# A change to a kernel

A Trainium2 kernel in raw Bass. Each change is traced through the code before it is run; then its result is given, and at the end why.

## The inputs

From the reference program:

~~~python
D_MODEL = 2048
BATCH = 1
SEQ = 512
DEPTH = 1
HEAD_DIM = 64
ATTN_GROUPS = ((128, 1), (512, 4), (2048, 16))
N_ATTN_GROUPS = len(ATTN_GROUPS)
ATTN_HEADS_PER_GROUP = 8
ATTN_HEADS = N_ATTN_GROUPS * ATTN_HEADS_PER_GROUP
ATTN_WIDTH = ATTN_HEADS * HEAD_DIM
ATTN_OUT_WIDTH = ATTN_HEADS_PER_GROUP * HEAD_DIM
ALIBI_MAX_BIAS = 8.0
RWKV_HEADS = 16
RWKV_WIDTH = RWKV_HEADS * HEAD_DIM
DECAY_LORA = 64
ICLR_LORA = 64
GATE_LORA = 160
N_DIRS = 2
N_BRANCHES = 2
RWKV_IN_WIDTH = 3 * RWKV_WIDTH + DECAY_LORA + ICLR_LORA + GATE_LORA
IN_WIDTH = 3 * ATTN_WIDTH + RWKV_IN_WIDTH + N_BRANCHES * D_MODEL
FFN_HIDDEN = -(-8 * D_MODEL // (3 * 256)) * 256
RMS_EPS = 1e-6
GN_EPS = 64e-5
L2_EPS = 1e-12
NEG_INF = -1e30
kernel_name = 'hybrid_dilated_attn_rwkv7_swiglu'
_drawn_inputs = setup_inputs
def setup_inputs(seed: int = 0) -> dict:
    key = jax.random.key(seed)
    ks = jax.random.split(key, 26)
    f32 = jnp.float32
    def nrm(k, shape, scale):
        return jax.random.normal(k, shape, f32) * scale
    L, C = DEPTH, RWKV_WIDTH
    ramp = jnp.linspace(-6.0, -1.0, C, dtype=f32)
    return {
        'x': nrm(ks[0], (BATCH, SEQ, D_MODEL), 1.0),
        'norm1_w': 1.0 + nrm(ks[1], (L, D_MODEL), 0.05),
        'w_in': nrm(ks[2], (L, D_MODEL, IN_WIDTH), D_MODEL ** -0.5),
        'b_gate': nrm(ks[3], (L, N_BRANCHES, D_MODEL), 0.1),
        'q_norm_w': 1.0 + nrm(ks[4], (L, HEAD_DIM), 0.05),
        'k_norm_w': 1.0 + nrm(ks[5], (L, HEAD_DIM), 0.05),
        'shift_mu_prev': jax.random.uniform(ks[6], (L, RWKV_IN_WIDTH), f32, 0.0, 0.5),
        'shift_mu_next': jax.random.uniform(ks[7], (L, RWKV_IN_WIDTH), f32, 0.0, 0.5),
        'decay_w0': ramp + nrm(ks[8], (L, N_DIRS, C), 0.1),
        'decay_w2': nrm(ks[9], (L, N_DIRS, DECAY_LORA, C), 0.5 * DECAY_LORA ** -0.5),
        'iclr_a0': nrm(ks[10], (L, N_DIRS, C), 0.1),
        'iclr_a2': nrm(ks[11], (L, N_DIRS, ICLR_LORA, C), 0.5 * ICLR_LORA ** -0.5),
        'gate_g2': nrm(ks[12], (L, GATE_LORA, C), GATE_LORA ** -0.5),
        'k_k': 0.85 + nrm(ks[13], (L, C), 0.05),
        'k_a': 1.0 + nrm(ks[14], (L, C), 0.05),
        'r_k': nrm(ks[15], (L, RWKV_HEADS, HEAD_DIM), 0.1),
        'ln_x_w': 1.0 + nrm(ks[16], (L, C), 0.05),
        'ln_x_b': nrm(ks[17], (L, C), 0.02),
        'w_branch_attn': nrm(ks[18], (L, ATTN_OUT_WIDTH, D_MODEL), ATTN_OUT_WIDTH ** -0.5),
        'w_branch_rwkv': nrm(ks[19], (L, C, D_MODEL), C ** -0.5),
        'w_out': nrm(ks[20], (L, D_MODEL, D_MODEL), D_MODEL ** -0.5),
        'norm2_w': 1.0 + nrm(ks[21], (L, D_MODEL), 0.05),
        'w_ffn_gate': nrm(ks[22], (L, D_MODEL, FFN_HIDDEN), D_MODEL ** -0.5),
        'w_ffn_up': nrm(ks[23], (L, D_MODEL, FFN_HIDDEN), D_MODEL ** -0.5),
        'w_ffn_down': nrm(ks[24], (L, FFN_HIDDEN, D_MODEL), FFN_HIDDEN ** -0.5),
    }
def setup_inputs(seed=0):
    import zlib
    import numpy as np
    out = dict(_drawn_inputs(seed))
    spreads = {}
    factors = {'b_gate': 4.112,
     'q_norm_w': 8.0,
     'k_norm_w': 8.0,
     'decay_w2': 4.689,
     'iclr_a0': 4.052,
     'k_k': 4.098,
     'k_a': 2.991,
     'ln_x_w': 3.573,
     'ln_x_b': 8.0}
    for name, (base, spread) in spreads.items():
        noise = np.random.default_rng([zlib.crc32(name.encode()), seed]).standard_normal(out[name].shape)
        drawn = base * np.exp(spread * noise) if base else spread * noise
        out[name] = __import__('jax').numpy.asarray(drawn.astype(out[name].dtype))
    for name, factor in factors.items():
        out[name] = (out[name] * factor).astype(out[name].dtype)
    return out
~~~

## The kernel

This version passes the check below. Parts that the changes do not touch are left out, as marked.

~~~python
from contextlib import ExitStack
import numpy as np
import concourse.bass as bass
from concourse import mybir
F32 = mybir.dt.float32
F32R = mybir.dt.float32r
ALU = mybir.AluOpType
ACT = mybir.ActivationFunctionType
AX = mybir.AxisListType
P = 128
SEQ, D_MODEL = 512, 2048
TT = SEQ // P
# ... lines 13 to 51 left out
def two_faced(nc, ctx, name, shape):
    with nc.sbuf_tensor(name + "_rounded", shape, F32R) as rounded:
        pass
    return rounded, ctx.enter_context(nc.sbuf_tensor(name + "_plain", shape, F32))
def weight_stream(nc, ctx, g, tag=""):
    g.w_raw = [ctx.enter_context(nc.sbuf_tensor(f"w_raw{s}{tag}", [P, KD, P], F32)) for s in range(2)]
    g.w_hi = [ctx.enter_context(nc.sbuf_tensor(f"w_hi{s}{tag}", [P, KD, P], F32R)) for s in range(2)]
    g.w_lo = [ctx.enter_context(nc.sbuf_tensor(f"w_lo{s}{tag}", [P, KD, P], F32R)) for s in range(2)]
# ... lines 60 to 62 left out
    g.w_used = nc.alloc_semaphore(f"w_used{tag}")
    g.out_ready = nc.alloc_semaphore(f"out_ready{tag}")
    g.out_stored = [nc.alloc_semaphore(f"out_stored{s}{tag}") for s in range(2)]
class Step:
    def __init__(self, c, it=0, per=0, outer=0, outer_per=0, loads=0):
        self.c, self.it, self.per, self.outer, self.outer_per = c, it, per, outer, outer_per
        self.slot, self.loads = c % 2, loads
    def count(self, back=0):
        return self.outer * self.outer_per + self.it * self.per + (self.c - back + 1)
    def slot_count(self, back=0):
        return (self.outer * (8 * self.outer_per) + self.it * (8 * self.per)
                + 16 * ((self.c - back) // 2 + 1 + self.loads))
def load_slab(sp, g, n, parts):
    if n.c >= 2:
        sp.wait_ge(g.w_lo_ready, n.count(2))
    at = 0
    for i, (k, view) in enumerate(parts):
        ins = sp.dma_start(g.w_raw[n.slot][:, at:at + k, :], view)
        ins.then_inc(g.w_landed[n.slot], 16)
        at += k
def split_hi(act, g, n, k, dmas=None):
# ... lines 84 to 86 left out
    act.copy(g.w_hi[n.slot][:, 0:k, :], g.w_raw[n.slot][:, 0:k, :]).then_inc(g.w_hi_ready, 1)
def split_lo(pool, g, n, k):
# ... lines 89 to 91 left out
    pool.tensor_tensor(g.w_lo[n.slot][:, 0:k, :], g.w_raw[n.slot][:, 0:k, :],
                       g.w_hi[n.slot][:, 0:k, :].bitcast(F32), ALU.subtract).then_inc(g.w_lo_ready, 1)
def products(pe, g, n, ks, bank, hi, lo, start=True, stop=True):
    ins = None
    for j, (kw, ka) in enumerate(ks):
        wh, wl = g.w_hi[n.slot][:, kw, :], g.w_lo[n.slot][:, kw, :]
        pe.matmul(bank, wl, hi[:, ka, :], start=start and j == 0, stop=False)
        pe.matmul(bank, wh, lo[:, ka, :], start=False, stop=False)
        ins = pe.matmul(bank, wh, hi[:, ka, :], start=False, stop=stop and j == len(ks) - 1)
    return ins
def param(g, name, i=0, n=1):
    at = PARAMS[name][0] + i
    return g.params[:, at:at + n]
def phase_setup(nc, g, a, xt):
    with ExitStack() as ctx:
# ... lines 107 to 153 left out
        with nc.Block() as block:
# ... lines 155 to 227 left out
            def _(dve):
# ... lines 229 to 255 left out
                for k in range(KD):
# ... lines 257 to 259 left out
                    dve.tensor_tensor(g.h_lo[:, k, :], h_f32[:, k % 2, :], g.h_hi[:, k, :].bitcast(F32),
                                      ALU.subtract).then_inc(hl_ready, 1)
def phase_project(nc, g, a, zt):
# ... lines 263 to 274 left out
    with ExitStack() as ctx:
# ... lines 276 to 307 left out
        with nc.Block() as block:
# ... lines 309 to 408 left out
            def _(pe):
# ... lines 410 to 416 left out
                for j, (row, kind, z, p) in enumerate(lora_jobs):
                    if j >= 2:
                        pe.wait_ge(l_ev, j - 1)
                    o, c = lbank[j % 2][:, :], slice(p * P, (p + 1) * P)
# ... lines 421 to 423 left out
                    else:
                        r = slice(0, 64) if kind == "w" else slice(64, 128)
# ... lines 426 to 451 left out
            def _(dve):
                def shift(src, dst, ti, rows=P, it=None):
                    def pr(name):
                        if it is None:
                            return param(g, name, ti)[0:rows, :]
                        return g.params[0:rows, bass.ds(it * UN + (PARAMS[name][0] + ti), 1)]
# ... lines 458 to 460 left out
                    cnt = (lambda k: base + k) if it is None else (lambda k: it * (2 * UN) + (base + k))
# ... lines 462 to 505 left out
                def turn(base, i, kind, norms, w, tile, first=False):
                    for j in range(UN):
                        st = Step(base + j, i, UN)
                        drain(st, first and j < 2)
                        if kind != "norm":
# ... lines 511 to 518 left out
                            else:
                                shift(raw[st.slot], out[st.slot], tile + j, it=i).then_inc(g.out_ready, 1)
# ... lines 521 to 536 left out
NQ = 4
# ... lines 538 to 542 left out
NGATE = 32
KH = KD // 2
RAW_RING, HI_RING = 5, 4
HS = SEQ // 2
PE_SLOT = (("x1", "u"), ("ab", "v"), ("lx", "u"), ("ak", "v"), ("x3", "u"), ("ta", "v"), ("tb", "v"), ("qg", "u"),
           ("tk", "v"), ("tv", "v"), ("yh", "u"), ("akv", "v"), ("ts", "u"))
GATE_TILES = {"ab": 2, "ak": 2, "tb": 3, "tv": 2, "akv": 3, "ts": 4}
DVE_SLOT = (("ab", "v"), ("xadd", "u"), ("ak", "v"), ("decays", "w"), ("qg", "u"), ("operands", "w"), ("state", "u"))
# ... lines 551 to 559 left out
def has_stage(name, n):
    if not 0 <= n < NUNIT:
        return False
    return name not in ("ts", "st", "state") or (n // 2) % NCH < NCH - 1
# ... lines 564 to 568 left out
            if has_stage(name, n):
                c += 1
                counts[name, n] = c
    return counts
PE_AT, DVE_AT, ACT_AT = (slot_counts(s) for s in (PE_SLOT, DVE_SLOT, ACT_SLOT))
def scan_masks(pool, g, made_masks):
    c = [0]
    def count(ins):
        ins.then_inc(made_masks, 1)
        c[0] += 1
    count(pool.memset(g.seg[:, :], 1.0))
    count(pool.memset(g.order[:, :, :], 1.0))
    pool.wait_ge(made_masks, c[0])
    sv = g.seg[:, :].rearrange("p (q c) -> p q c", c=CH)
    count(pool.affine_select(out=sv, in_=sv, compare_op=ALU.not_equal, fill=0.0, base=0,
                             pattern=[[0, NQ], [1, CH]], channel_multiplier=0))
    count(pool.tensor_tensor(g.eyes[:, :], g.ident[:, 0:CH], g.ident[:, CH:2 * CH], ALU.add))
    for j, op in enumerate((ALU.is_gt, ALU.is_ge)):
        count(pool.affine_select(out=g.order[:, j, :], in_=g.order[:, j, :], compare_op=op, fill=0.0, base=CH,
                                 pattern=[[1, CH]], channel_multiplier=-1))
    pool.wait_ge(made_masks, c[0])
    for j, op in enumerate((ALU.is_gt, ALU.is_ge)):
        count(pool.affine_select(out=g.order[0:CH, j, :], in_=g.order[0:CH, j, :], compare_op=op, fill=0.0, base=0,
                                 pattern=[[1, CH]], channel_multiplier=-1))
def phase_scan(nc, g, a, zt, yt, nb, yb):
    w_in = a["w_in"].rearrange("l (k p) n -> (l p) k n", p=P)
    with ExitStack() as ctx:
        sb = lambda n, s, d=F32: ctx.enter_context(nc.sbuf_tensor(n, s, d))
        sem = nc.alloc_semaphore
        S2 = range(2)
        bank = [ctx.enter_context(nc.psum_tensor(f"sbank{b}", [P, NQ, P], F32)) for b in range(6)]
        gbank = [ctx.enter_context(nc.psum_tensor(f"gbank{b}", [P, SEQ], F32)) for b in range(2)]
        r_in, k_in, kk_in, sw_in, ic_in, v_in = (sb(n, [P, NQ, CH]) for n in ("r_in", "k_in", "kk_in", "sw_in", "ic_in", "v_in"))
        cum, ex, e_inv, b0 = (sb(n, [P, NQ, CH]) for n in ("cum", "ex", "e_inv", "b0"))
        e_in, e_ex = sw_in, ex
        a_bd, b_bd, k_bd, v_bd, ak_bd = (sb(n, [P, NQ, P]) for n in ("a_bd", "b_bd", "k_bd", "v_bd", "ak_bd"))
        n_sb = sb("n_sb", [P, NQ, CH])
        y_sb = sb("y_sb", [P, NQ, CH])
        x1, w_bd, u_bd, qg = (sb(n, [P, NQ, P]) for n in ("x1", "w_bd", "u_bd", "qg"))
        state = [sb(f"state{s}", [P, NQ, P]) for s in S2]
        xar = [sb(f"xar{i}", [P, NQ, 3 * CH]) for i in range(NSET)]
        rb, rk, v_t = ([sb(f"{n}{i}", [P, NQ, P]) for i in range(NSET)] for n in ("rb", "rk", "v_t"))
        low = [sb(f"low{s}", [P, NQ, P]) for s in S2]
        g_end = [sb(f"g_end{i}", [P, NQ]) for i in range(NSET + 1)]
        d_bd = [sb(f"d_bd{i}", [P, NQ, P]) for i in range(2)]
        both_blocks = sb("blocks", [2 * HALF, HALF, HALF])
        blocks = [both_blocks[HALF * i:HALF * i + HALF, :, :] for i in range(2)]
        both_steps = sb("inv_step", [2 * HALF, 256])
        w_lo, w_raw = two_faced(nc, ctx, "gate_w", [P, RAW_RING * KH, P])
        w_hi = sb("gate_w_hi", [P, HI_RING * KH, P], F32R)
        gate = [sb(f"gate{i}", [P, SEQ]) for i in range(2)]
        b_in, bonus = sb("b_in", [P, 5, HS]), sb("bonus", [P, HS])
        made, taken_dve, taken_act = sem("scan_made"), sem("scan_taken_dve"), sem("scan_taken_act")
        zeroed, prep_chain, prep_ready = sem("scan_zeroed"), sem("prep_chain"), sem("prep_ready")
        landed, n_stored, y_stored = sem("in_landed"), sem("n_stored"), sem("y_stored")
        n_landed = [sem(f"n_landed{i}") for i in range(2)]
        inverted, inv_chain = sem("inverted"), sem("inv_chain")
        inv_stored = [sem(f"inv_stored{i}") for i in range(2)]
        d_landed = [sem(f"d_landed{i}") for i in range(2)]
        w_landed = [sem(f"gate_w_landed{i}") for i in range(RAW_RING)]
        hi_ready, lo_ready, w_used, gate_taken = sem("gate_hi_ready"), sem("gate_lo_ready"), sem("gate_w_used"), sem("gate_taken")
        gate_stored = [sem(f"gate_stored{i}") for i in range(2)]
        b_landed, b_chain, b_summed, b_ready, b_stored = (sem(n) for n in ("b_landed", "b_chain", "b_summed", "b_ready", "b_stored"))
        N_ZERO = 5 + 2 + 2 + 2
        def place(n):
            it, s = divmod(n, 2)
            h, i = divmod(it, NCH)
            return s, h, (i * CH if s == 0 else SEQ - CH - i * CH)
        def ordered(t, s):
            return t[:, :, ::-1] if s else t[:, :, :]
        def by_scan(t, s):
            return t[:, ::-1, :] if s else t[:, :, :]
        def raw_half(t, h):
            return t[:, (h % RAW_RING) * KH:(h % RAW_RING + 1) * KH, :]
        def hi_half(h):
            return w_hi[:, (h % HI_RING) * KH:(h % HI_RING + 1) * KH, :]
        with nc.Block() as block:
            @block.gpsimd
            def _(pool):
                for t in (a_bd, b_bd, k_bd, v_bd, ak_bd, w_bd, u_bd, *d_bd):
# ... lines 649 to 654 stand in the diff
                    pool.wait_ge(n_landed[it % 2], 64 * (it // 2 + 1))
                    done = it * 61
                    pool.memset(m[:, :, :].rearrange("p i t -> p (i t)")[:, 0:HALF * HALF:HALF + 1], 1.0).then_inc(inv_chain, 1)
                    done += 1
                    for j in range(HALF - 2, 0, -1):
                        n = HALF - 1 - j
                        shape = [HALF, j, n]
                        st = step[:, 0:j * n].rearrange("p (i t) -> p i t", t=n)
                        pool.tensor_tensor(st, m[:, 0:j, j:j + 1].broadcast_to(shape), m[:, j:j + 1, j + 1:HALF].broadcast_to(shape),
                                           ALU.mult).then_inc(inv_chain, 1)
                        pool.wait_ge(inv_chain, done + 1)
# ... lines 666 to 671 stand in the diff
                def load(n):
                    s, h, at = place(n)
                    rows = lambda base: zt[base + h * (NQ * P):base + (h + 1) * (NQ * P), at:at + CH].rearrange("(q p) c -> p q c", p=P)
                    for dst, base in ((sw_in, ROW_SW + s * RW), (kk_in, ROW_KK), (ic_in, ROW_IC + s * RW), (k_in, ROW_RKV + RW),
                                      (r_in, ROW_RKV), (v_in, ROW_RKV + 2 * RW)):
                        sp.dma_start(dst[:, :, :], rows(base)).then_inc(landed, 16)
                def weights(h):
                    if h >= RAW_RING:
                        sp.wait_ge(w_used, h - RAW_RING + 1)
                    c, k = h // 2, (h % 2) * KH
                    sp.dma_start(raw_half(w_raw, h), w_in[:, k:k + KH, COL_GATES + c * P:COL_GATES + (c + 1) * P]).then_inc(w_landed[h % RAW_RING], 16)
                def bonus_rows(b, row):
                    return zt[row + (b // 2) * P:row + (b // 2 + 1) * P, (b % 2) * HS:(b % 2 + 1) * HS]
                weights(0)
                load(0)
                for h in range(1, 4):
                    weights(h)
                for slot in SLOTS:
                    u, v, w = (unit_at(slot, x) for x in "uvw")
                    c = slab_in(slot)
                    if 2 * c + 4 < 2 * NGATE:
                        weights(2 * c + 4)
                    if 0 <= v < NUNIT:
                        it, s = divmod(v, 2)
                        sp.wait_ge(taken_dve, DVE_AT["ab", v])
                        sp.dma_start(nb[it % 4, s].rearrange("q p t -> p q t"), n_sb[:, :, :]).then_inc(n_stored, 16)
                        if s == 1:
                            sp.wait_ge(n_stored, 16 * (v + 1))
                            if it >= 2:
                                sp.wait_ge(inv_stored[it % 2], 16 * (it // 2))
                            for z in S2:
                                src = nb[it % 4, z].rearrange("q (e i) t -> (q e) i t", e=2)
                                for hb in range(2):
                                    at = 8 * (2 * hb + z)
                                    sp.dma_start(blocks[it % 2][at:at + 8, :, :],
                                                 src[:, hb * HALF:(hb + 1) * HALF, hb * HALF:(hb + 1) * HALF]).then_inc(n_landed[it % 2], 16)
                    if 1 <= c <= NGATE:
                        sp.wait_ge(gate_taken, c)
                        sp.dma_start(zt[ROW_MIX + (c - 1) * P:ROW_MIX + c * P, :], gate[(c - 1) % 2][:, :]).then_inc(gate_stored[(c - 1) % 2], 16)
                    if slot % 2 and 0 <= slot + 1 < NUNIT:
                        it = (slot + 1) // 2
                        sp.wait_ge(inverted, it + 1)
                        sp.dma_start(yb[it % 2], blocks[it % 2][:, :, :].rearrange("p i t -> p (i t)")).then_inc(inv_stored[it % 2], 16)
                        sp.wait_ge(inv_stored[it % 2], 16 * (it // 2 + 1))
                        for s in S2:
                            n = 2 * it + s
                            if n >= 2:
                                sp.wait_ge(made, PE_AT["x3", n - 2])
                            else:
                                sp.wait_ge(zeroed, N_ZERO)
                            for hb in range(2):
                                src = yb[it % 2, 8 * (2 * hb + s):8 * (2 * hb + s) + 8, :].rearrange("(q e) (i t) -> e i q t", e=2, t=HALF)
                                for e in range(2):
                                    at = CH * e + HALF * hb
                                    sp.dma_start(d_bd[s][at:at + HALF, :, at:at + HALF], src[e]).then_inc(d_landed[s], 16)
                            for e in range(2):
                                at = CH * e
                                sp.dma_start(low[s][at:at + HALF, :, at + HALF:at + CH],
                                             nb[it % 4, s, :, at:at + HALF, HALF:CH].rearrange("q i t -> i q t")).then_inc(d_landed[s], 16)
                    if 2 * c + 5 < 2 * NGATE:
                        weights(2 * c + 5)
                    if 0 <= w < NUNIT - 1:
                        sp.wait_ge(taken_dve, DVE_AT["operands", w])
                        load(w + 1)
                    if 0 <= u < NUNIT:
                        s, h, at = place(u)
                        sp.wait_ge(taken_act, ACT_AT["y", u])
                        sp.dma_start(yt[s, h * NQ * P:(h + 1) * NQ * P, at:at + CH].rearrange("(q p) c -> p q c", p=P),
                                     y_sb[:, :, :]).then_inc(y_stored, 16)
                    if c % 2 == 0:
                        b = c // 2
                        if 1 <= b <= 2 * NPAIR:
                            sp.wait_ge(b_ready, b)
                            sp.dma_start(bonus_rows(b - 1, ROW_BONUS), bonus[:, :]).then_inc(b_stored, 16)
                        if b < 2 * NPAIR:
                            for i, row in enumerate((ROW_RKV, ROW_RKV + RW, ROW_RKV + 2 * RW, ROW_IC, ROW_IC + RW)):
                                sp.dma_start(b_in[:, i, :], bonus_rows(b, row)).then_inc(b_landed, 16)
                sp.wait_ge(y_stored, 16 * NUNIT)
                sp.wait_ge(b_stored, 16 * 2 * NPAIR)
                for i in range(2):
                    sp.wait_ge(gate_stored[i], 16 * (NGATE // 2))
            @block.scalar
            def _(act):
                def compact(dst, src, sem_taken):
                    act.copy(dst[0:CH, :, :], src[0:CH, :, 0:CH])
                    act.copy(dst[CH:P, :, :], src[CH:P, :, CH:P]).then_inc(sem_taken, 1)
                def spread(dst, src, sem_taken):
                    act.copy(dst[0:CH, :, 0:CH], src[0:CH, :, :])
                    act.copy(dst[CH:P, :, CH:P], src[CH:P, :, :]).then_inc(sem_taken, 1)
                def high(h):
                    if h < 2 * NGATE:
                        act.wait_ge(w_landed[h % RAW_RING], 16 * (h // RAW_RING + 1))
                        if h >= HI_RING:
                            act.wait_ge(w_used, h - HI_RING + 1)
                        act.copy(hi_half(h), raw_half(w_raw, h)).then_inc(hi_ready, 1)
                for h in range(3):
                    high(h)
                for slot in SLOTS:
                    c = slab_in(slot)
                    if 1 <= c <= NGATE:
                        act.wait_ge(w_used, 2 * c)
                        if c >= 3:
                            act.wait_ge(gate_stored[(c - 1) % 2], 16 * ((c - 1) // 2))
                        act.copy(gate[(c - 1) % 2][:, :], gbank[(c - 1) % 2][:, :]).then_inc(gate_taken, 1)
                    for name, which in ACT_SLOT:
                        n = unit_at(slot, which)
                        if name == "tk":
                            high(2 * c + 3)
                        if not has_stage(name, n):
                            continue
                        s, st = n % 2, n % NSET
                        if name == "x1":
                            act.wait_ge(made, PE_AT["x1", n])
                            act.copy(x1[:, :, :], bank[0][:, :, :]).then_inc(taken_act, 1)
                        elif name == "ta":
                            act.wait_ge(made, PE_AT["ta", n])
                            compact(xar[st][:, :, CH:P], bank[4], taken_act)
                        elif name == "tb":
                            act.wait_ge(made, PE_AT["tb", n])
                            compact(rb[st][:, :, CH:P], bank[5], taken_act)
                        elif name == "wx":
                            act.wait_ge(made, PE_AT["x3", n])
                            spread(w_bd, bank[0][:, :, CH:P], taken_act)
                        elif name == "ux":
                            spread(u_bd, bank[0][:, :, 0:CH], taken_act)
                        elif name == "tk":
                            act.wait_ge(made, PE_AT["tk", n])
                            compact(rk[st][:, :, CH:P], bank[1], taken_act)
                        elif name == "tv":
                            act.wait_ge(made, PE_AT["tv", n])
                            act.copy(v_t[st][:, :, :], bank[4][:, :, :]).then_inc(taken_act, 1)
                        elif name == "exps":
                            act.wait_ge(taken_dve, DVE_AT["decays", n])
                            act.activation(g_end[n % (NSET + 1)][:, :], by_scan(cum, s)[:, :, CH - 1], ACT.Exp, scale=-DECAY_SCALE)
                            act.activation(e_in[:, :, :], cum[:, :, :], ACT.Exp, scale=-DECAY_SCALE)
                            act.activation(e_ex[:, :, :], ex[:, :, :], ACT.Exp, scale=-DECAY_SCALE)
                            act.activation(e_inv[:, :, :], cum[:, :, :], ACT.Exp, scale=DECAY_SCALE).then_inc(taken_act, 1)
                        elif name == "akv":
                            act.wait_ge(made, PE_AT["akv", n])
                            compact(xar[st][:, :, 0:CH], bank[3], taken_act)
                        elif name == "y":
                            act.wait_ge(made, PE_AT["yh", n])
                            if n >= 1:
                                act.wait_ge(y_stored, 16 * n)
                            act.copy(ordered(y_sb, s), bank[0][:, :, 0:CH]).then_inc(taken_act, 1)
                        elif name == "st":
                            spread(w_bd, bank[0][:, :, CH:P], taken_act)
                    high(2 * c + 4)
            @block.vector
            def _(dve):
                dve.wait_ge(zeroed, N_ZERO)
# ... lines 823 to 837 stand in the diff
                    dve.wait_ge(b_landed, 80 * (b + 1))
                    dve.tensor_tensor(b_in[:, 3, :], b_in[:, 3, :], b_in[:, 4, :], ALU.add).then_inc(b_chain, 1)
                    dve.wait_ge(b_chain, 4 * b + 1)
                    dve.tensor_scalar(b_in[:, 3, :], b_in[:, 3, :], -2.0, par("k_a"), ALU.add, ALU.mult).then_inc(b_chain, 1)
                    dve.wait_ge(b_chain, 4 * b + 2)
                    dve.scalar_tensor_tensor(out=b_in[:, 3, :], in0=b_in[:, 3, :], scalar=2.0, in1=b_in[:, 1, :],
                                             op0=ALU.add, op1=ALU.mult).then_inc(b_chain, 1)
                    dve.wait_ge(b_chain, 4 * b + 3)
                    dve.scalar_tensor_tensor(out=b_in[:, 0, :], in0=b_in[:, 0, :], scalar=par("r_k"), in1=b_in[:, 3, :],
                                             op0=ALU.mult, op1=ALU.mult).then_inc(b_chain, 1)
                def bonus_out(b):
                    dve.wait_ge(b_summed, b + 1)
# ... lines 850 to 871 stand in the diff
                        h = n // (2 * NCH)
                        if name == "ab":
                            dve.wait_ge(made, PE_AT["ab", n])
                            if n >= 1:
                                dve.wait_ge(n_stored, 16 * n)
                            dve.tensor_tensor(n_sb[:, :, :], bank[1][:, :, 0:CH], strict, ALU.mult)
                            dve.tensor_tensor(rb[st][:, :, 0:CH], bank[1][:, :, CH:P], within, ALU.mult).then_inc(taken_dve, 1)
                        elif name == "xadd":
                            dve.wait_ge(made, PE_AT["lx", n])
                            dve.tensor_tensor(xar[st][:, :, 0:P], xar[st][:, :, 0:P], bank[2][:, :, :], ALU.add).then_inc(taken_dve, 1)
                        elif name == "ak":
                            dve.wait_ge(made, PE_AT["ak", n])
                            for e in range(2):
                                r = slice(CH * e, CH * e + CH)
                                dve.tensor_tensor(ak_bd[r, :, r], bank[3][r, :, 0:CH], strict[r], ALU.mult)
                            dve.tensor_tensor(rk[st][:, :, 0:CH], bank[3][:, :, CH:P], within, ALU.mult).then_inc(taken_dve, 1)
                        elif name == "decays":
                            links = 4 * n
                            dve.wait_ge(landed, 96 * (n + 1))
                            flat = lambda t: t[:, :, :].rearrange("p q c -> p (q c)")
                            sw = flat(sw_in)[:, ::-1] if s else flat(sw_in)
                            dve.tensor_tensor_scan(flat(cum), g.seg[:, :], sw, 0.0, ALU.mult, ALU.add).then_inc(prep_chain, 1)
                            dve.tensor_tensor(b0[:, :, :], kk_in[:, :, :], ic_in[:, :, :], ALU.mult).then_inc(prep_chain, 1)
                            ka = param(g, "k_a", h * NQ, NQ).unsqueeze(2).broadcast_to([P, NQ, CH])
                            dve.wait_ge(prep_chain, links + 2)
                            dve.tensor_tensor(flat(ex), flat(cum), sw, ALU.subtract).then_inc(taken_dve, 1)
                            dve.scalar_tensor_tensor(out=ic_in[:, :, :], in0=ic_in[:, :, :], scalar=-1.0, in1=ka,
                                                     op0=ALU.add, op1=ALU.mult).then_inc(prep_chain, 1)
                            dve.wait_ge(prep_chain, links + 3)
                            dve.scalar_tensor_tensor(out=k_in[:, :, :], in0=ic_in[:, :, :], scalar=1.0, in1=k_in[:, :, :],
                                                     op0=ALU.add, op1=ALU.mult).then_inc(prep_chain, 1)
                        elif name == "qg":
                            dve.wait_ge(made, PE_AT["qg", n])
                            dve.tensor_tensor(qg[:, :, 0:CH], xar[st][:, :, P:3 * CH], bank[2][:, :, 0:CH], ALU.add)
                            dve.tensor_tensor(qg[:, :, CH:P], eyes, bank[2][:, :, CH:P], ALU.add).then_inc(taken_dve, 1)
                        elif name == "operands":
                            dve.wait_ge(taken_act, ACT_AT["exps", n])
                            dve.wait_ge(prep_chain, 4 * n + 4)
                            if n >= 1:
                                dve.wait_ge(made, PE_AT["tv", n - 1])
                            if n >= NSET:
                                dve.wait_ge(taken_dve, DVE_AT["qg", n - NSET])
                            t = xar[st]
                            dve.scalar_tensor_tensor(out=t[:, :, CH:P], in0=ordered(kk_in, s), scalar=-1.0, in1=by_scan(e_ex, s),
                                                     op0=ALU.mult, op1=ALU.mult).then_inc(prep_ready, 1)
                            dve.tensor_tensor(t[:, :, P:3 * CH], ordered(r_in, s), by_scan(e_in, s), ALU.mult)
                            for e in range(2):
                                r = slice(CH * e, CH * e + CH)
                                dve.tensor_tensor(b_bd[r, :, r], ordered(b0, s)[r], by_scan(e_inv, s)[r], ALU.mult)
                                dve.tensor_tensor(k_bd[r, :, r], ordered(k_in, s)[r], by_scan(e_inv, s)[r], ALU.mult)
                                dve.tensor_copy(v_bd[r, :, r], ordered(v_in, s)[r])
                            dve.wait_ge(prep_ready, n + 1)
                            for e in range(2):
                                r = slice(CH * e, CH * e + CH)
                                ins = dve.tensor_copy(a_bd[r, :, r], t[r, :, CH:P])
                            ins.then_inc(taken_dve, 1)
                        elif name == "state":
                            dve.wait_ge(made, PE_AT["ts", n])
                            ge = g_end[n % (NSET + 1)][:, :].unsqueeze(2).broadcast_to([P, NQ, P])
                            dve.tensor_tensor(state[s][:, :, :], bank[5][:, :, :], ge, ALU.mult).then_inc(taken_dve, 1)
                    if bonus_in(c) is not None:
                        bonus_out(bonus_in(c))
            @block.tensor
            def _(pe):
                Q = range(NQ)
                def gate_tile(c, k):
                    h, kk = 2 * c + k // KH, k % KH
                    if k == 0:
                        if c >= 2:
                            pe.wait_ge(gate_taken, c - 1)
                            if c % 2 == 0:
                                pe.wait_ge(b_ready, c // 2)
                    if kk == 0:
                        pe.wait_ge(lo_ready, h + 1)
                    wh, wl, o = hi_half(h)[:, kk, :], raw_half(w_lo, h)[:, kk, :], gbank[c % 2][:, :]
                    pe.matmul(o, wl, g.h_hi[:, k, :], start=k == 0, stop=False)
                    pe.matmul(o, wh, g.h_lo[:, k, :], start=False, stop=False)
                    ins = pe.matmul(o, wh, g.h_hi[:, k, :], start=False, stop=k == KD - 1)
                    if kk == KH - 1:
                        ins.then_inc(w_used, 1)
                def stage(name, n, s, st):
# ... lines 953 to 959 left out
                    elif name == "ab":
                        pe.wait_ge(taken_dve, DVE_AT["operands", n])
# ... lines 962 to 965 left out
                    elif name == "lx":
                        pe.wait_ge(taken_act, ACT_AT["x1", n])
                        if n >= 1:
                            pe.wait_ge(taken_dve, DVE_AT["qg", n - 1])
# ... lines 970 to 985 left out
                    elif name == "tb":
                        before = [x for x in (n - AHEAD - 1, n - AHEAD - 2) if has_stage("state", x)]
                        if n >= 1:
                            pe.wait_ge(taken_act, ACT_AT["tb", n - 1])
                        if before:
                            pe.wait_ge(taken_dve, DVE_AT["state", before[0]])
                        for q in Q:
                            ins = pe.transpose(bank[5][:, q, :], b_bd[:, q, :], g.ident[:, :])
                    elif name == "qg":
# ... lines 995 to 1005 left out
                    elif name == "yh":
                        first = (n // 2) % NCH == 0
                        pe.wait_ge(taken_act, ACT_AT["ux", n])
                        pe.wait_ge(taken_dve, DVE_AT["qg", n])
                        if not first:
                            pe.wait_ge(taken_dve, DVE_AT["state", n - 2])
                        for q in Q:
# ... lines 1013 to 1015 left out
                            if not first:
                                ins = pe.matmul(o, state[s][:, q, :], qg[:, q, :], start=False, stop=True)
# ... lines 1018 to 1022 left out
                    elif name == "ts":
# ... lines 1024 to 1026 left out
                        elif n >= 1 and has_stage("state", n - 1):
                            pe.wait_ge(taken_dve, DVE_AT["state", n - 1])
# ... lines 1029 to 1031 left out
                for slot in SLOTS:
                    c, k = slab_in(slot), 0
                    for name, which in PE_SLOT:
# ... lines 1035 to 1037 left out
                        if c < NGATE:
# ... lines 1039 to 1041 left out
                        if name == "akv" and bonus_in(c) is not None:
                            b = bonus_in(c)
                            pe.wait_ge(b_chain, 4 * b + 4)
                            pe.wait_ge(gate_taken, min(c, NGATE))
# ... lines 1046 to 1053 left out
def phase_attention(nc, g, zt, oat):
# ... lines 1055 to 1057 left out
    with ExitStack() as ctx:
# ... lines 1059 to 1090 left out
        with nc.Block() as block:
# ... lines 1092 to 1133 left out
            def _(pe):
                pe.wait_ge(consts, 17)
                with pe.Fori(0, NP) as j:
# ... lines 1137 to 1145 left out
                    def scores(u):
                        gr, e = U[u]
                        r = slice(64 * e, 64 * e + 64)
# ... lines 1149 to 1159 left out
                    def weighted(u):
# ... lines 1161 to 1171 left out
                        for t in range(4):
                            for b in range(nb):
                                vi = vstarts(0).index(windows(t) + b * P) if gr == 0 else t
# ... lines 1175 to 1211 left out
            def _(dve):
# ... lines 1213 to 1217 left out
                with dve.Fori(0, NP) as j:
# ... lines 1219 to 1235 left out
                    def file(u):
# ... lines 1237 to 1240 left out
                        r = slice(64 * e, 64 * e + 64)
# ... lines 1242 to 1254 left out
def phase_combine(nc, ctx, g, oat, mx_all, dn_all, u_all, sel, sc_ps, pt_ps, pv_ps, vt_ps):
# ... lines 1256 to 1274 left out
    with nc.Block() as block:
# ... lines 1276 to 1303 left out
        def _(dve):
# ... lines 1305 to 1318 left out
            for gr in range(3):
                dve.tensor_tensor(m_row[gr][:, :], m_row[gr][:, :], m_top[:, :], ALU.subtract).then_inc(m_sub, 1)
# ... lines 1321 to 1340 left out
def phase_output(nc, g, a, zt, yt, xt, oat, out):
# ... lines 1342 to 1352 left out
    with ExitStack() as ctx:
# ... lines 1354 to 1401 left out
        with nc.Block() as block:
# ... lines 1403 to 1637 left out
            def _(pool):
# ... lines 1639 to 1650 left out
                for k in range(KA):
                    pool.wait_ge(oa_high, k + 1)
                    pool.tensor_tensor(g.oa_lo[:, k, :], oa_f[:, k, :], g.oa_hi[:, k, :].bitcast(F32), ALU.subtract).then_inc(oa_ready, 1)
                for m in range(10):
                    split_lo(pool, g, Step(m), KA)
                for p in range(NP):
                    pool.wait_ge(ohi_ready, p + 1)
                    pool.tensor_tensor(g.or_lo[:, p, :], go[p % 2], g.or_hi[:, p, :].bitcast(F32), ALU.subtract).then_inc(olo_ready, 1)
                    split_lo(pool, g, Step(10 + p), KA if 10 + p < SB else KB)
                def low_merged(m, j):
                    pool.wait_ge(mhi_ready, m + 1)
                    pool.tensor_tensor(one(act_lo[:, bass.ds(m, 1), :]), merged[j], one(act_hi[:, bass.ds(m, 1), :].bitcast(F32)),
                                       ALU.subtract).then_inc(mlo_ready, 1)
# ... lines 1664 to 1694 left out
            def _(dve):
# ... lines 1696 to 1757 left out
                def low(k):
                    dve.wait_ge(h2hi_ready, k + 1)
                    dve.scalar_tensor_tensor(out=act_lo[:, k, :], in0=x2[:, k, :], scalar=param(g, "norm2", k),
                                             in1=act_hi[:, k, :].bitcast(F32), op0=ALU.mult, op1=ALU.subtract).then_inc(h2lo_ready, 1)
# ... lines 1762 to 1781 left out
                with dve.Fori(0, NBLK) as b:
                    with dve.Fori(0, HB) as i:
# ... lines 1784 to 1795 left out
                        dve.tensor_tensor(one(hid_lo[:, bass.ds(i, 1), :]), act_f, one(hid_hi[:, bass.ds(i, 1), :].bitcast(F32)),
                                          ALU.subtract).then_inc(hlo_ready, 1)
# ... lines 1798 to 1860 left out
~~~

## The check

Each version is built for the chip and then run in the instruction-level simulator with its race detector on. The run must end, and the outputs must be finite and agree with the reference within bounds. A version can fail by a data race, a semaphore race, a deadlock, NaN or inf, wrong values, a read of memory that it has not written, or a refusal by the build. The simulator fills memory that was never written with NaN and refuses most reads of bytes that still belong to an earlier tile.

## Change 1, to the kernel above

~~~diff
--- before.py
+++ after.py
@@ -649,6 +649,13 @@
                     pool.memset(t[:, :, :], 0.0).then_inc(zeroed, 1)
                 for t in low:
                     pool.memset(t[:, :, :], 0.0).then_inc(zeroed, 1)
+                def low_half(h):
+                    if h < 2 * NGATE:
+                        pool.wait_ge(hi_ready, h + 1)
+                        pool.tensor_tensor(raw_half(w_lo, h), raw_half(w_raw, h), hi_half(h).bitcast(F32), ALU.subtract).then_inc(lo_ready, 1)
+                        pool.wait_ge(lo_ready, h + 1)
+                for h in range(6):
+                    low_half(h)
                 for it in range(NUNIT // 2):
                     m = blocks[it % 2]
                     step = both_steps[HALF * (it % 2):HALF * (it % 2) + HALF, :]
@@ -666,6 +673,8 @@
                         pool.tensor_tensor(m[:, 0:j, j + 1:HALF], m[:, 0:j, j + 1:HALF], st, ALU.add).then_inc(inv_chain, 1)
                         done += 2
                         pool.wait_ge(inv_chain, done)
+                        if n in (4, 11, 18, 25):
+                            low_half(4 * it + 6 + (4, 11, 18, 25).index(n))
                     pool.engine_nop().then_inc(inverted, 1)
             @block.sync
             def _(sp):
@@ -823,15 +832,6 @@
                 strict = g.order[:, 0:1, :].broadcast_to([P, NQ, CH])
                 within = g.order[:, 1:2, :].broadcast_to([P, NQ, CH])
                 eyes = g.eyes[:, :].unsqueeze(1).broadcast_to([P, NQ, CH])
-                def low_part(h, q):
-                    if h >= 2 * NGATE:
-                        return
-                    if q == 0:
-                        dve.wait_ge(hi_ready, h + 1)
-                    r = slice(q * (KH // 2), (q + 1) * (KH // 2))
-                    ins = dve.tensor_tensor(raw_half(w_lo, h)[:, r, :], raw_half(w_raw, h)[:, r, :], hi_half(h)[:, r, :].bitcast(F32), ALU.subtract)
-                    if q == 1:
-                        ins.then_inc(lo_ready, 1)
                 def bonus_terms(b):
                     def par(name):
                         return param(g, name, b // 2)
@@ -850,22 +850,12 @@
                     if b >= 1:
                         dve.wait_ge(b_stored, 16 * b)
                     dve.tensor_tensor(bonus[:, :], b_in[:, 2, :], gbank[0][:, 0:HS], ALU.mult).then_inc(b_ready, 1)
-                for h in range(2):
-                    for q in range(2):
-                        low_part(h, q)
                 for slot in SLOTS:
                     c = slab_in(slot)
-                    low_part(2 * c + 2, 0)
                     for name, which in DVE_SLOT:
                         n = unit_at(slot, which)
                         if name == "decays" and bonus_in(c) is not None:
                             bonus_terms(bonus_in(c))
-                        if name == "qg":
-                            low_part(2 * c + 2, 1)
-                        if name == "operands":
-                            low_part(2 * c + 3, 0)
-                        if name == "state":
-                            low_part(2 * c + 3, 1)
                         if not has_stage(name, n):
                             continue
                         s, st = n % 2, n % NSET
~~~

### Trace

1. The diff, in order.
- Hunk 1 (gpsimd): adds `low_half(h)`. It waits on `hi_ready`, reads `w_raw` and `w_hi`, writes `w_lo`, increments `lo_ready` and waits on it. It is called for h = 0..5 before the inversions.
- Hunk 2 (gpsimd): adds `low_half(4 * it + 6 + idx)` inside the inversion, at n = 4, 11, 18, 25.
- Hunk 3 (vector): removes `low_part`, with its wait on `hi_ready` and its increment of `lo_ready`.
- Hunk 4 (vector): removes all calls of it, for halves 0, 1 and for 2c+2, 2c+3 per slot.

2. Is every half made exactly once and in order? HALF is 32 because `done = it * 61` equals one memset plus 30 pairs, j = 30..1. So n = HALF-1-j runs 1..30 and meets all of 4, 11, 18, 25. With 8 chunks (512/64), 2 directions and 2 head halves, NUNIT is 32 and `it` runs 0..15. Trip 0 gives halves 6..9, trip 7 gives 34..37, trip 14 gives 62, 63 and then 64, 65, which `if h < 2 * NGATE` drops. Trip 15 gives none. Halves 0..63 come out in order, so `lo_ready` is h+1 after half h, the value `pe.wait_ge(lo_ready, h + 1)` asks for.

3. Do the added instructions upset `inv_chain`? `low_half` increments only `lo_ready`. It stands after `pool.wait_ge(inv_chain, done)`, so all earlier inversion steps are complete, and the next step's count is unchanged. Nothing in it touches `m` or `step`. Its own wait on `lo_ready` completes it before the next Pool instruction. `N_ZERO` = 11 still matches 9 + 2 memsets, all before it.

4. Operands: [128, 8, 128] in SBUF, F32 minus an F32 bitcast, into F32R. This is the form `split_lo` already issues on `pool`, and no PSUM operand is involved, which the Trainium skill's GPSIMD page forbids. Output and first input are the two faces of one allocation, at identical offsets with 4-byte elements, so each element replaces itself.

5. Who orders the bytes? Raw half h is landed by SP; ACT waits for `w_landed` and copies to `w_hi`, with `.then_inc(hi_ready, 1)` on the copy. Pool waits `hi_ready >= h+1`, so ACT's read of raw is finished before Pool overwrites it. PE waits for `lo_ready`, and its last tile increments `w_used`. SP's `weights(h)` waits `w_used >= h-4`, meaning half h-5 is consumed, the previous tenant of the 5-slot ring. `high(h)` waits `w_used >= h-3`, meaning half h-4 is consumed, the tenant of the 4-slot ring. PE's consumption follows Pool's completion in both cases. Closed by `ins.then_inc(w_used, 1)`.

6. Semaphore races: `lo_ready` has one incrementer, Pool, and `hi_ready` one, ACT. Pool waits after each of its own increments. No wait can be met by a different engine's increment.

7. Startup deadlock? Pool sits in halves 0..5 before inversion 0. Halves 0..2 need `high(0..2)`, done before ACT's slots. Half 3 needs `high(3)` at c = 0, "tk". Half 4 needs `high(4)` at the end of c = 0, which needs `w_used >= 1`: PE using half 0, already available. Half 5 needs `high(5)` at c = 1, `w_used >= 2`, and `weights(5)`, issued by SP in c = 0 after `w_used >= 1`. None of these needs an inversion. The finished inversion 0 is first wanted by SP's `inverted` wait at slot -1.

8. Steady state. `slab_in`, `unit_at` and AHEAD are left out. Printed lines imply much: `load(0)` precedes the loop and each slot issues `load(w + 1)`, so w = 0 in the first slot; `weights(0..3)` then `weights(2 * c + 4)` put c = 0 there. `tb` looks back to state n-AHEAD-1, so v = u + AHEAD, and operands of v come one slot earlier, so w = v + 1. Hence c = w = slot + AHEAD + 1.

9. Inversion `it` gets its data when v = 2it+1, at c = 2it+2. PE first needs its first low half, 4it+6, at c = 2it+3. At c = 2it+2 PE needs halves 4it+4 and 4it+5, which come from inversion it-1; for it = 0 those are 4 and 5, in the preloaded six. So no gate tile blocks the `ab` that feeds its own inversion. Trip 7: landed at c = 16, PE at c = 16 needs 32, 33 from trip 6, and at c = 17 needs 34, from trip 7 at n = 4. Last: trip 14 lands at c = 30 and supplies 62, 63 for c = 31.

10. Does an inversion wait for a half that cannot arrive? Inversion it-1 ends with half 4it+5. `high(4it+5)` is ACT at c = 2it+1, "tk", needing `w_used >= 4it+2`, that is slab 2it started on its second half and finished it. Its `weights` is issued by SP at c = 2it by the `2 * c + 5` line, after the `inverted` wait of a slot if that slot has one. SP wants inversion it-1 at slot 2it-3, so c = 2it-2+AHEAD. With AHEAD of 3 or more this lies past c = 2it, so the DMA is already issued. With AHEAD = 2 it would be the same slot and a cycle.

11. What is AHEAD? With AHEAD = 2 the data of `it` would land and be awaited in one slot, leaving no time for 61 Pool steps. With 3, inversion it-1 is stored at c = 2it+1, before `it` lands at 2it+2, so one `blocks` buffer would do. The double buffering (`blocks[it % 2]`, the guard `if it >= 2`) fits 4. The definition itself is not printed; the evidence favours a value where step 10 closes.

12. SP with AHEAD = 4, c = 2it+2: `weights(4it+8)` waits `w_used >= 4it+4`, slab 2it+1, fed by inversion it-1. Then the n stores go out, then the wait for inversion it-1, whose last needs (half 4it+5) were issued two slots before. At c = 2it+3 `weights(4it+11)` waits `w_used >= 4it+7`, half 4it+6, from inversion `it`, already landed. No cycle.

13. Did the removed DVE wait on `hi_ready` order anything else? `ab`, `ak`, `xadd`, `qg` and `state` each wait on `made`. `operands` waits `ACT_AT["exps", n]`, `prep_chain` and `made` of tv n-1. `decays` overwrites `cum`, whose reader `exps` n-1 was awaited by `operands` n-1. Bonus steps keep `b_landed`, `b_chain`, `b_summed`, `b_stored`. ACT-to-DVE orders such as `akv` before `xadd` pass through PE's `taken_act` wait in `lx`. None leans on `hi_ready`.

14. DVE same-engine dependences: `prep_chain`, `b_chain` and `prep_ready` waits stand in the printed code, so removing interposed instructions exposes nothing.

15. Arithmetic is the same subtraction in fp32, so values hold. The riskiest access is Pool's in-place write over `w_raw`, closed by `pool.wait_ge(hi_ready, h + 1)` and by SP's `w_used` wait. The residual risk is a cycle through the unseen AHEAD. The forecast is a pass.

Verdict before the run: it passes the check (chance of passing: 87 in 100).

### Result

The version passed the check. It also gave the right result on a Trainium2 chip.

## Why change 1 passed

A near version failed with a data race:

~~~text
RaceCondition: Serialization hazard (Pool instruction with Q7 core 2 reading SBUF partitions 32-47 then Pool instruction with Q7 core 0 reading SBUF partitions 32-47): the earlier instruction is Pool instruction #218 and engine Pool is only synchronized with Pool instructions through #217 when the current instruction issues; two Q7 cores both reading, or both writing, the same 16 SBUF partitions at the same time can corrupt data and hang the Pool engine (seen on trn2 hardware). Make the Pool engine wait for the earlier instruction's completion before it issues the current one.
Earlier instruction:
[cut]
~~~

From that version to this one:

~~~diff
--- before.py
+++ after.py
@@ -654,4 +654,5 @@
                         pool.wait_ge(hi_ready, h + 1)
                         pool.tensor_tensor(raw_half(w_lo, h), raw_half(w_raw, h), hi_half(h).bitcast(F32), ALU.subtract).then_inc(lo_ready, 1)
+                        pool.wait_ge(lo_ready, h + 1)
                 for h in range(6):
                     low_half(h)
~~~

The easiest place to break is the join between two partition maps on Pool. `low_half` covers all 128 partitions from start 0, so core 2 reads 32-47. In odd trips `m = blocks[it % 2]` and `step` start at partition 32 (HALF is 32), so core 0 reads 32-47.

The rule comes from the message: two Q7 cores both reading, or both writing, the same 16 partitions can corrupt data and hang the engine. Different buffers do not help. The GPSIMD page adds that consecutive Pool instructions are no barrier between cores. Its stale-data case is a different hazard.

The line that keeps it right is `pool.wait_ge(lo_ready, h + 1)` after the subtraction. The near version lacked only that line. Its message gives core 2, then core 0, both on 32-47, with Pool synchronized only through #217 when #218 was the earlier instruction. The pair is likely the `low_half` called at n = 4 of `it` = 1 and the next inversion `tensor_tensor`.

In the other direction `pool.wait_ge(inv_chain, done)` stands before each call inside the inversion. The data hand-over holds by `pool.wait_ge(hi_ready, h + 1)`, PE's `lo_ready` wait, and the `w_used` waits of SP and ACT. Halves 0 to 63 come out once each and in order.

The trace in hindsight. Step 3 holds the deciding fact, "completes it before the next Pool instruction", but gives no reason why this matters: the start-32 operands and the core map are absent. Step 15 instead calls "Pool's in-place write over `w_raw`" the riskiest access, so the real risk was closed almost by accident. Steps 8 and 10 to 12 rest on left-out definitions (`slab_in`, `unit_at`, AHEAD) and infer AHEAD; the pass shows that no cycle arises with the real values, without showing that AHEAD is 4. The simulator pass settles the doubt about deadlock for the simulated run; the reported correct chip run adds one good run there. The near version on a chip: not run.

To carry over. When full-height Pool work is inserted among Pool instructions whose operands start at another partition, map each operand's Q7 cores from its start partition and check for a completion wait at both joins, even when the buffers are disjoint.
